# Adaptive-norm transformer block: two gated feed-forward layers around a recurrent mixer

A Trainium2 kernel in Tile, and a series of changes to it. Each change is traced through the code, then its result is given.

The kernel normalises two token streams, applies adaptive scale and shift, and runs a feed-forward layer, a mixer built from a delta-rule and a state-space recurrence, a second feed-forward layer and a final norm. Each weight unit is loaded by DMA into a `raw` tile and split into a high part `hi` on ScalarE and a remainder `lo` on VectorE or GpSimd; `mm3`, or the same three matmuls written out, then accumulates three partial products per block in PSUM. `ffn` walks its 22 blocks in chunks, and each chunk keeps its results in `aH` and `aL` beside `hH`, `hL` and the residual `self.x`, all under the tag `s4`. Every tag has a fixed number of slots, a tile holds its slot until its last access ends, and tracked dependencies on the tiles order the engines.

## The inputs

The reference program's inputs, by name, type and shape:

~~~text
x: float32 [1, 256, 1024]
c: float32 [1, 1024]
ctx: float32 [1, 256, 1024]
c_ctx: float32 [1024]
w_ada: float32 [1, 1024, 9216]
b_ada: float32 [1, 9216]
norm_g: float32 [1, 3, 1024]
ffn_w_gu: float32 [1, 2, 1024, 5632]
ffn_w_down: float32 [1, 2, 2816, 1024]
w_in: float32 [1, 1024, 10848]
gdn_conv_w: float32 [1, 5, 3072]
gdn_A_log: float32 [1, 2, 8]
gdn_dt_bias: float32 [1, 2, 8]
gdn_norm_g: float32 [1, 128]
mb_conv_w: float32 [1, 5, 2560]
mb_conv_b: float32 [1, 2560]
mb_A_log: float32 [1, 2, 32]
mb_dt_bias: float32 [1, 2, 32]
mb_D: float32 [1, 32]
mb_norm_g: float32 [1, 2048]
w_branch_gdn: float32 [1, 1024, 1024]
w_branch_mb: float32 [1, 2048, 1024]
w_out: float32 [1, 1024, 1024]
final_g: float32 [1024]
~~~

## The kernel

This version passes the check below. Parts that the changes do not touch are left out, as marked.

~~~python
from contextlib import ExitStack
import concourse.bass as bass
import concourse.tile as tile
from concourse import mybir
F32 = mybir.dt.float32
F32R = mybir.dt.float32r
AF = mybir.ActivationFunctionType
ALU = mybir.AluOpType
AX = mybir.AxisListType
PSUM = bass.MemoryType.PSUM
DRAM = bass.MemoryType.DRAM
P = 128
D = 1024
KD = 8
NL = 256
NT = 512
FF = 2816
MF = 22
EPS = 1e-6
TF = (2, 3, 0, 1)
TB = (3, 2, 1, 0)
S4 = 18
BANKS = dict(mm=3, tr=2, ch=2, sd=1)
NRAW, NHI, NLO = 3, 3, 3
TAGS = dict(tA=5, tS=3, tL=2, tM=3)
T4 = 2
TC_KW = dict(schedule_with_timeline_sim=True)
CHUNKS = (6, 6, 6, 4)
ADA_PE = [3, 6, 9, 12, 15]
ADA_ORDER = list(range(16))
def body(tc, I, out, dbg=None):
    nc = tc.nc
    with ExitStack() as ctx:
        Kernel(tc, ctx, I, out, dbg).run()
class Ks:
    def __init__(self, kern, nk, n, name, dt=F32R):
        w = min(nk, 1024 // n)
        self.t = [kern.s4([P, w, n], name, dt) for _ in range(-(-nk // w))]
        self.w = w
    def __getitem__(self, k):
        return self.t[k // self.w][:, k % self.w]
class Packed:
    def __init__(self, t):
        self.t = t
    def __getitem__(self, k):
        j = k // 2
        return self.t[j // 2 * 2][:, k % 2, NL * (j % 2):NL * (j % 2) + NL]
class Ring:
    def __init__(self, kern, nslots, name, tag="s4"):
        if tag == "s4":
            t = [kern.s4([P, 2, 512], f"{name}{i}") for i in range(nslots)]
        else:
            t = [kern.tp.tile([P, 2, 512], F32, tag=tag, bufs=nslots, name=f"{name}{i}") for i in range(nslots)]
        self.b = [x[:, j] for x in t for j in range(2)]
        self.i = 0
    def __call__(self, shape=None):
        a = self.b[self.i % len(self.b)]
        self.i += 1
        if shape is None:
            return a
        if len(shape) == 2:
            return a[:, 0:shape[1]]
        return a[:, 0:shape[1] * shape[2]].rearrange("p (a b) -> p a b", a=shape[1])
class Kernel:
    def __init__(self, tc, ctx, I, out, dbg):
        self.tc, self.nc, self.I, self.out = tc, tc.nc, I, out
        self.dbg = dbg or (lambda name, ap: None)
        pool = lambda name, bufs=1, **kw: ctx.enter_context(tc.tile_pool(name=name, bufs=bufs, **kw))
        self.cp = pool("const")
        self.wp = pool("wts")
        self.sp = pool("data")
        self.tp = pool("tmp")
        self.pm = pool("psm", space=PSUM)
        self.ps = pool("pss", space=PSUM)
        self.dp = pool("scr", space=DRAM)
        self.wprio = 2000000
    def const(self, shape, name, dt=F32):
        return self.cp.tile(shape, dt, name=name)
    def load_const(self, name, shape, bcast=False):
        t = self.const(shape, name)
        src = self.I[name]
        self.nc.scalar.dma_start(t, src.to_broadcast(shape) if bcast else src)
        return t
    def s4(self, shape, name, dt=F32):
        return self.sp.tile(shape, dt, tag="s4", bufs=S4, name=name)
    def prio(self, p):
        self.tc.cur_priority = 1000000 * p
    def t4(self, shape, name, dt=F32, bufs=3):
        return self.tp.tile(shape, dt, tag="t4", bufs=T4, name=name)
    def t2(self, shape, name, dt=F32, tag="tA"):
        return self.tp.tile(shape, dt, tag=tag, bufs=TAGS[tag], name=name)
    def mmp(self, shape=(P, 512), name="acc"):
        return self.pm.tile(list(shape), F32, tag="mm", bufs=BANKS["mm"], name=name)
    def smp(self, shape=(P, 512), name="psx", tag="tr"):
        return self.ps.tile(list(shape), F32, tag=tag, bufs=BANKS[tag], name=name)
    def unit(self, src, eng="dve"):
        nc = self.nc
        n = src.shape[-1]
        keep, self.tc.cur_priority = self.tc.cur_priority, self.wprio
        raw = self.raw([P, n], "raw")
        nc.sync.dma_start(raw, src)
        hi = self.wp.tile([P, n], F32R, tag="whi", bufs=NHI, name="whi")
        nc.scalar.copy(hi, raw)
        lo = self.wp.tile([P, n], F32R, tag="wlo", bufs=NLO, name="wlo")
        eng = nc.gpsimd if eng == "pool" else nc.vector
        eng.tensor_tensor(lo, raw, hi.bitcast(F32), op=ALU.subtract)
        self.wprio = self.tc.cur_priority
        self.tc.cur_priority = keep
        return hi, lo
    def raw(self, shape, name):
        return self.wp.tile(shape, F32, tag="raw", bufs=NRAW, name=name)
    def mm3(self, acc, wh, wl, xh, xl, start, stop):
        mm = self.nc.tensor.matmul
        mm(acc, wh, xh, start=start, stop=False)
        mm(acc, wh, xl, start=False, stop=False)
        mm(acc, wl, xh, start=False, stop=stop)
    def run(self):
        self.prio(1)
        self.setup()
        self.ada_first()
        hH, hL = self.norm_h(0, NT)
        bg = self.ada_rest()
        self.ffn(0, hH, hL, NT, bg)
        hH, hL = self.norm_h(1, NT)
        self.mixer(hH, hL)
        hH, hL = self.norm_h(2, NL)
        self.ffn(1, hH, hL, NL, None)
        self.final()
    def setup(self):
        nc, I = self.nc, self.I
        self.x = [Ks(self, KD, NL, "xl", F32), Ks(self, KD, NL, "xc", F32)]
        self.cs = [self.tp.tile([P, D], F32, tag="tt", bufs=3, name="cs") for _ in range(2)]
        for i in range(2):
            nc.sync.dma_start(self.cs[i], I["crow"][:, i].to_broadcast([P, D]))
        cT = self.const([P, KD, 2], "cT")
        nc.scalar.dma_start(cT, I["cT"])
        self.cTs = self.const([P, KD, 2], "cTs")
        nc.scalar.activation(self.cTs, cT, AF.Silu)
        for i in range(2):
            nc.scalar.activation(self.cs[i], self.cs[i], AF.Silu)
        self.junk = self.t4([P, D], "junk")
        for i, n in enumerate(("xl", "xc")):
            for j in range(2):
                nc.scalar.dma_start(self.x[i].t[j], I[n][:, 4 * j:4 * j + 4])
        self.norm_g = self.load_const("norm_g", [P, 3, KD])
        self.b_ada = self.load_const("b_ada", [P, 72])
        ones = self.ones = self.const([P, P], "ones")
        nc.vector.memset(ones, 1.0)
        self.mhalf = self.const([P, 1], "mhalf")
        nc.vector.memset(self.mhalf, -0.5)
        def tri(name, op, sign):
            t = self.const([P, P], name)
            nc.gpsimd.affine_select(out=t, in_=ones, pattern=[[-sign, P]], base=0, channel_multiplier=sign,
                                    compare_op=op, fill=0.0)
            return t
        self.ident = tri("ident", ALU.is_equal, 1)
        self.UT = tri("UT", ALU.is_ge, -1)
        self.LT = tri("LT", ALU.is_ge, 1)
        self.ada = [self.const([P, 72], "ada_l"), self.const([P, 40], "ada_c")]
    def ada_col(self, w, s, t):
        self.nc.vector.tensor_tensor_reduce(
            out=self.junk, in0=w, in1=self.cs[s], scale=1.0, scalar=0.0,
            op0=ALU.mult, op1=ALU.add, accum_out=self.ada[s][:, t:t + 1])
    def ada_first(self):
# ... lines 165 to 168 left out
        for q in range(8):
            w = Ks(self, 2, D, "wada", F32)
            for j in range(2):
                nc.sync.dma_start(w[j], self.I["wada01"][q][:, j])
                m = ADA_ORDER[2 * q + j]
                if m in ADA_PE:
                    i = ADA_PE.index(m)
                    for k in range(KD):
                        nc.tensor.matmul(pa[:, i], w[j][:, k * P:k * P + P], self.cTs[:, k], start=k == 0, stop=k == KD - 1)
                    for s in range(2):
                        nc.vector.tensor_copy(self.ada[s][:, m:m + 1], pa[:, i, s:s + 1])
                else:
                    iv += 1
                    self.ada_col(w[j], 0, m)
                    if iv % 3 == 1 and iv < 10:
                        pr = self.t4([P, D], "adap")
                        nc.gpsimd.tensor_tensor(pr, w[j], self.cs[1], op=ALU.mult)
                        nc.scalar.activation(pr, pr, AF.Copy, accum_out=self.ada[1][:, m:m + 1])
                    else:
                        self.ada_col(w[j], 1, m)
        for s in range(2):
            a = self.ada[s][:, 0:16]
            nc.vector.tensor_tensor(a, a, self.b_ada[:, 0:16], op=ALU.add)
    def ada_rest(self):
        nc = self.nc
        def gen():
            for t in range(16, 72):
                w = self.raw([P, D], "wadat")
                nc.sync.dma_start(w, self.I["wadaT"][t - 16])
                for s in range(2 if t < 40 else 1):
                    self.ada_col(w, s, t)
                if t in (23, 39, 47, 71):
                    lo = {23: 16, 39: 24, 47: 40, 71: 48}[t]
                    for s in range(2 if t < 40 else 1):
                        a = self.ada[s][:, lo:t + 1]
                        nc.vector.tensor_tensor(a, a, self.b_ada[:, lo:t + 1], op=ALU.add)
                yield
        return gen()
    def rsqrt(self, out, in_, scale, eps):
        self.nc.vector.tensor_scalar(out=out, in0=in_, scalar1=scale, scalar2=eps, op0=ALU.mult, op1=ALU.add)
        mh = self.mhalf
        if len(out.shape) == 3:
            mh = mh.rearrange("p (a o) -> p a o", o=1)
        self.nc.gpsimd.tensor_tensor(out, out, mh.to_broadcast(list(out.shape)), op=ALU.pow)
    def rstd_rows(self, n, name):
        nc = self.nc
        acc = self.t2([P, n], "sqa")
        for k in range(KD):
            sq = acc if k == 0 else self.t2([P, n], "sq")
            nc.scalar.activation(sq[:, 0:NL], self.x[0][k], AF.Square)
            if n == NT:
                nc.scalar.activation(sq[:, NL:NT], self.x[1][k], AF.Square)
            if k:
                (nc.vector if k == KD - 1 else nc.gpsimd).tensor_tensor(acc, acc, sq, op=ALU.add)
        nt = n // P
        ps = self.smp([P, nt], "pss", "sd")
        for t in range(nt):
            nc.tensor.matmul(ps[:, t:t + 1], acc[:, t * P:t * P + P], self.ones[:, 0:1], start=True, stop=True)
        r = self.const([P, nt], name)
        self.rsqrt(r, ps, 1.0 / D, EPS)
        pr = self.smp([P, n], "psr", "sd")
        for t in range(nt):
            nc.tensor.matmul(pr[:, t * P:t * P + P], r[:, t:t + 1].to_broadcast([P, P]), self.ident, start=True, stop=True)
        return pr
    def norm_h(self, i, n):
        nc = self.nc
        streams = [(0, 0, NL)] + ([(1, NL, NT)] if n == NT else [])
        r = self.rstd_rows(n, f"rstd{i}")
        if i == 0:
            rp, r = r, self.t2([P, n], "rsb")
            nc.scalar.copy(r, rp)
        sc = []
        for s, a, b in streams:
            g = self.const([P, KD], f"sc{i}{s}")
            c0 = 24 * i + 8
            nc.vector.scalar_tensor_tensor(out=g, in0=self.ada[s][:, c0:c0 + 8], scalar=1.0,
                                           in1=self.norm_g[:, i], op0=ALU.add, op1=ALU.mult)
            sc.append(g)
        hH = Ks(self, KD, n, f"hH{i}")
        hL = Ks(self, KD, n, f"hL{i}")
        if i == 0:
            xn = Ks(self, KD, n, "xn", F32)
            for k in range(KD):
                for s, a, b in streams:
                    (nc.vector if k % 2 else nc.gpsimd).tensor_tensor(xn[k][:, a:b], self.x[s][k], r[:, a:b], op=ALU.mult)
        for k in range(KD):
            t = self.t2([P, n], "ht")
            for (s, a, b), g in zip(streams, sc):
                sh = self.ada[s][:, 24 * i + k:24 * i + k + 1]
                if i == 0:
                    nc.scalar.activation(hH[k][:, a:b], xn[k][:, a:b], AF.Identity, bias=sh, scale=g[:, k:k + 1])
                    nc.vector.tensor_scalar(out=t[:, a:b], in0=xn[k][:, a:b], scalar1=g[:, k:k + 1], scalar2=sh,
                                            op0=ALU.mult, op1=ALU.add)
                    (nc.vector if k % 2 else nc.gpsimd).tensor_tensor(hL[k][:, a:b], t[:, a:b], hH[k].bitcast(F32)[:, a:b], op=ALU.subtract)
                else:
                    nc.vector.scalar_tensor_tensor(out=t[:, a:b], in0=self.x[s][k], scalar=g[:, k:k + 1],
# ... lines 265 to 269 left out
    def ffn(self, i, hH, hL, n, bg):
# ... lines 271 to 275 left out
        m0 = 0
        for ch in CHUNKS:
            aH, aL = Ks(self, ch, n, "aH"), Ks(self, ch, n, "aL")
            for m in range(ch):
                acc = []
                for gu in range(2):
                    wh, wl = self.unit(wgu[2 * (m0 + m) + gu])
                    a = self.mmp([P, n])
                    for k in range(KD):
                        sl = slice(k * P, k * P + P)
                        self.mm3(a, wh[:, sl], wl[:, sl], hH[k], hL[k], k == 0, k == KD - 1)
                    acc.append(a)
                sg = self.t2([P, n], "sg")
# ... lines 289 to 297 left out
            if m0 == 0:
                for s, a, b in streams:
                    g = self.const([P, KD], f"hg{i}{s}")
                    nc.vector.tensor_scalar(out=g, in0=self.ada[s][:, gcol:gcol + 8], scalar1=0.5, scalar2=None,
                                            op0=ALU.mult)
# ... lines 303 to 321 left out
    def final(self):
        nc = self.nc
        fg = self.load_const("final_g", [P, KD])
        r = self.rstd_rows(NL, "rstdf")
        for k in range(KD):
            y = self.t2([P, NL], "y")
            nc.vector.scalar_tensor_tensor(out=y, in0=self.x[0][k], scalar=fg[:, k:k + 1], in1=r,
                                           op0=ALU.mult, op1=ALU.mult)
            nc.sync.dma_start(self.out[:, k], y)
    def proj(self, name, u, hH, hL, n, lo="pool"):
        wh, wl = self.unit(self.I[name][u], lo)
        acc = self.mmp([P, n])
        for k in range(KD):
            sl = slice(k * P, k * P + P)
            self.mm3(acc, wh[:, sl], wl[:, sl], hH[k][:, 0:n], hL[k][:, 0:n], k == 0, k == KD - 1)
        return acc
    def conv_silu(self, acc, n, cw, outt=None, bias=None):
        nc = self.nc
        R = n // 64
# ... lines 341 to 358 left out
    def mixer(self, hH, hL):
        nc, I = self.nc, self.I
        self.hH, self.hL = hH, hL
        self.xsd = self.dp.tile([P, KD, NL], F32, name="xsd")
# ... lines 363 to 395 left out
    def mix_setup(self):
# ... lines 397 to 399 left out
        for b in self.cbuf:
            nc.gpsimd.memset(b, 0.0)
        self.cwg = self.load_const("cwg", [P, 24, 5])
        self.cwm = self.load_const("cwm", [P, 20, 5])
        self.cbias = self.load_const("cbm", [P, 20])
        for t in (self.cwg, self.cwm, self.cbias):
            V.tensor_scalar(out=t, in0=t, scalar1=0.5, scalar2=None, op0=ALU.mult)
        self.alog = self.load_const("alog", [P, 80], True)
        self.mbd = self.load_const("mbD", [P, 32], True)
        self.mbg = self.load_const("mbg", [P, 16])
        self.gng = self.load_const("gng", [P, 1])
        V.tensor_scalar(out=self.gng, in0=self.gng, scalar1=0.5, scalar2=None, op0=ALU.mult)
        dt = lambda shape, name: self.dp.tile(shape, F32, name=name)
        self.gsd = dt([8, 8, P], "gsd")
        self.bsd = dt([8, 4, 2, P], "bsd")
        self.asd = dt([2, 64, P], "asd")
        self.ksc = dt([4, P, 8, P], "ksc")
        self.vsc = dt([4, P, 8, P], "vsc")
        self.xsc = dt([4, P, 2048], "xsc")
        self.gsc = dt([16, P, NL], "gsc")
        self.zAsc = dt([8, P, NL], "zAsc")
        self.zsc = dt([2, 4, P, 512], "zsc")
        self.Lsd = dt([8, 8, P, P], "Lsd")
        self.Tsd = dt([P, 2, 32, 32], "Tsd")
    def abdt(self):
        nc, V, I = self.nc, self.nc.vector, self.I
        hH, hL = self.hH, self.hL
        C = self.const
        raw = self.raw([P, KD, 96], "rawabd")
        nc.sync.dma_start(raw, I["wabd"])
        wh = self.wp.tile([P, KD, 96], F32R, tag="whi", bufs=NHI, name="whabd")
        nc.scalar.copy(wh, raw)
        wl = self.wp.tile([P, KD, 96], F32R, tag="wlo", bufs=NLO, name="wlabd")
        V.tensor_tensor(wl, raw, wh.bitcast(F32), op=ALU.subtract)
        pab = self.smp([P, 4, 96], "pab", "ch")
        mm = nc.tensor.matmul
        for t in range(4):
            sl = slice(t * P, t * P + P)
            for k in range(KD):
                mm(pab[:, t], hH[k][:, sl], wh[:, k], start=k == 0, stop=False)
                mm(pab[:, t], hL[k][:, sl], wh[:, k], start=False, stop=False)
                mm(pab[:, t], hH[k][:, sl], wl[:, k], start=False, stop=k == KD - 1)
        xa = self.t2([P, 4, 96], "xa")
        ab = self.t2([P, 96], "abias")
        nc.scalar.dma_start(ab, I["abias"].to_broadcast([P, 96]))
        V.tensor_tensor(xa, pab, ab.rearrange("p (o c) -> p o c", o=1).to_broadcast([P, 4, 96]), op=ALU.add)
        bt = self.bt = C([P, 4, 16], "bt")
        nc.scalar.activation(bt, xa[:, :, 16:32], AF.Exp, scale=-1.0)
        V.tensor_scalar(out=bt, in0=bt, scalar1=1.0, scalar2=None, op0=ALU.add)
        V.reciprocal(bt, bt)
        nbt = self.nbt = C([P, 4, 16], "nbt")
        V.tensor_scalar(out=nbt, in0=bt, scalar1=-1.0, scalar2=None, op0=ALU.mult)
        sp = C([P, 4, 96], "spl")
        e = self.t2([P, 4, 96], "spe")
        z2 = self.t2([P, 4, 96], "spz")
        V.tensor_scalar(out=e, in0=xa, scalar1=-1.0, scalar2=None, op0=ALU.mult)
        V.tensor_tensor(e, e, xa, op=ALU.min)
        nc.scalar.activation(e, e, AF.Exp)
        V.tensor_scalar(out=sp, in0=e, scalar1=2.0, scalar2=None, op0=ALU.add)
        V.reciprocal(sp, sp)
# ... lines 460 to 483 left out
        pt = self.smp([P, 4, 80], "pto", "ch")
        mm(pt, self.ones, g, start=True, stop=True)
        gt = self.gt = C([P, 4, 80], "gt")
        V.tensor_copy(gt, pt)
# ... lines 488 to 496 left out
        rows = self.t2([16, 4, P], "rows_b")
        pr = self.smp([16, 4, P], "prow", "sd")
        for t in range(4):
            mm(pr[:, t], nbt[:, t], self.ident, start=True, stop=True)
        nc.scalar.copy(rows, pr)
        for d in range(2):
            nc.scalar.dma_start(self.bsd[:, :, d], rows[8 * d:8 * d + 8])
        for d, tri in ((0, self.UT), (1, self.LT)):
            pr = self.smp([8, 4, P], "prow", "sd")
            for t in range(4):
                mm(pr[:, t], g[:, t, 8 * d:8 * d + 8], tri, start=True, stop=True)
            rw = self.t2([8, 4, P], f"rows_g{d}")
            nc.scalar.copy(rw, pr)
            nc.scalar.dma_start(self.gsd.rearrange("h (t d) p -> h t d p", d=2)[:, :, d], rw)
            pr = self.smp([32, 2, P], "prow", "sd")
            for t in range(2):
                mm(pr[:, t], g[:, t, 16 + 32 * d:48 + 32 * d], tri, start=True, stop=True)
# ... lines 514 to 516 left out
    def l2(self, src, n, dst, scale, eps):
        nc, V = self.nc, self.nc.vector
        nt = n // P
        pv = self.smp([P, nt, P], "l2t")
        for t in range(nt):
            nc.tensor.transpose(pv[:, t], src[:, t * P:t * P + P], self.ident)
        sq = self.t2([P, nt, P], "l2q")
        nc.scalar.activation(sq, pv, AF.Square)
        r = self.tp.tile([P, nt], F32, tag="l2r", bufs=2, name="l2r")
        V.tensor_reduce(out=r, in_=sq, op=ALU.add, axis=AX.X)
        self.rsqrt(r, r, scale, eps)
        tok = self.t2([P, nt, P], "l2n")
        V.tensor_tensor(tok, pv, r.rearrange("p (t o) -> p t o", o=1).to_broadcast([P, nt, P]), op=ALU.mult)
        pb = self.smp([P, n], "l2b")
        for t in range(nt):
            nc.tensor.transpose(pb[:, t * P:t * P + P], tok[:, t], self.ident)
        nc.scalar.copy(dst, pb)
        return tok
    def keys(self):
        nc, V = self.nc, self.nc.vector
        kT = self.kT = Ks(self, 8, NT, "kT", F32)
        N = self.N = self.n8([P, 2, 32, 32], "N")
# ... lines 539 to 541 left out
        for h in range(8):
# ... lines 543 to 548 left out
            for d in range(2):
                nc.gpsimd.affine_select(out=gr[:, :, d], in_=gr[:, :, d], pattern=[[0, 4], [-1, P]], base=0, channel_multiplier=1,
                                        compare_op=ALU.is_gt, fill=1e30 if d == 0 else -1e30)
                for t in range(4):
                    u = 8 * d + h
                    nc.scalar.activation(gr[:, t, d], gr[:, t, d], AF.Exp, scale=-1.0 if d == 0 else 1.0,
                                         bias=(self.gc if d == 0 else self.ngc)[:, t, u:u + 1])
            pg = self.smp([P, 4, P], "pg", "sd")
            for t in range(4):
                ts = slice(t * P, t * P + P)
# ... lines 559 to 566 left out
    def decay(self, t, d, flip, E=None):
# ... lines 568 to 571 left out
        if E is None:
            E = self.c4([P, 8, P], "E")
# ... lines 574 to 579 left out
    def c4(self, shape, name, dt=F32):
        return self.tp.tile(shape, dt, tag="c4", bufs=2, name=name)
    @staticmethod
    def bc(ap, n, w):
        return ap.rearrange("p (h o) -> p h o", o=1).to_broadcast([ap.shape[0], n, w])
    @staticmethod
    def rep(ap, n):
        return ap.rearrange("p (o c) -> p o c", o=1).to_broadcast([ap.shape[0], n, ap.shape[1]])
    def n8(self, shape, name):
        return self.sp.tile(shape, F32, tag="n8", bufs=2, name=name)
# ... lines 590 to 602 left out
    def tok_major(self, s, dst, name):
        nc = self.nc
        pv = self.smp([P, 4, P], "ptm")
        for t in range(4):
            nc.tensor.transpose(pv[:, t], s[:, t * P:t * P + P], self.ident)
        xt = self.t2([P, 4, P], name)
        nc.scalar.copy(xt, pv)
        nc.scalar.dma_start(dst, xt)
    def values(self):
        for h in range(8):
            acc = self.proj("wv", h, self.hH, self.hL, NT)
            s = self.conv_silu(acc, NT, self.cwg[:, 16 + h])
            self.tok_major(s, self.vsc[:, :, h].rearrange("t p c -> p t c"), "vt")
    def lat_h(self):
        nc = self.nc
        for i, X in enumerate((self.hH, self.hL)):
            for j in (0, 2):
                dst, src = X.t[j][:, :, NL:NT], X.t[j + 1].bitcast(F32)[:, :, 0:NL]
                if i:
                    nc.vector.tensor_copy(dst, src)
                else:
                    nc.scalar.copy(dst, src)
        self.hH, self.hL = Packed(self.hH.t), Packed(self.hL.t)
    def queries(self):
        qT = self.qT = Ks(self, 8, NL, "qT", F32)
        for h in range(8):
            acc = self.proj("wq", h, self.hH, self.hL, NL)
            s = self.conv_silu(acc, NL, self.cwg[:, h])
            self.l2(s, NL, qT[h], 128.0, 128.0 * EPS)
    def xs_part(self, m0, m1):
        for m in range(m0, m1):
            acc = self.proj("wxs", m, self.hH, self.hL, NT)
            s = self.conv_silu(acc, NT, self.cwm[:, m], None, self.cbias[:, m:m + 1])
            self.tok_major(s, self.xsc[:, :, m * P:m * P + P].rearrange("t p c -> p t c"), "xst")
    def BC_part(self):
        nc = self.nc
        BT = self.BT = self.s4([P, 2, NT], "BT")
        BC = self.s4([P, 1024], "BC")
        CT = self.CT = BC[:, 0:512].rearrange("p (g n) -> p g n", g=2)
        Btok = self.Btok = BC[:, 512:1024].rearrange("p (t g n) -> p t g n", t=2, g=2)
        for gi in range(2):
# ... lines 644 to 646 left out
            for t in range(2):
                nc.tensor.transpose(pv[:, t], BT[:, gi, NL + t * P:NL + t * P + P], self.ident)
            nc.scalar.copy(Btok[:, :, gi], pv)
        self.lat_h()
# ... lines 651 to 653 left out
    def z_gen(self):
        nc, V = self.nc, self.nc.vector
        for cb in range(4):
            accs = [self.mmp([P, 512]) for _ in range(2)]
            for kk in range(4):
                wh, wl = self.unit(self.I["wzB"][4 * cb + kk], "pool")
                for j in range(2):
                    k = 2 * kk + j
                    wsl = slice(512 * j, 512 * j + 512)
                    for t in range(2):
                        sl = slice(t * P, t * P + P)
                        mm = nc.tensor.matmul
                        mm(accs[t], self.hH[k][:, sl], wh[:, wsl], start=k == 0, stop=False)
                        mm(accs[t], self.hH[k][:, sl], wl[:, wsl], start=False, stop=False)
                        mm(accs[t], self.hL[k][:, sl], wh[:, wsl], start=False, stop=k == 7)
            for t in range(2):
# ... lines 670 to 688 left out
    def merge(self, s):
        nc, V = self.nc, self.nc.vector
        tiles = (TF[s], TB[s])
        bt, nbt, bc = self.bt, self.nbt, self.bc
        lo, hi = slice(0, 64), slice(64, 128)
        idl, idh = self.ident[lo, lo], self.ident[hi, hi]
        TT = [self.tp.tile([P, 8, P], F32, tag="tt", bufs=3, name=f"TT{d}") for d in range(2)]
        TD = self.t2([P, 8, 64], "TD", tag="tM")
        V.memset(TT[0][hi, :, lo], 0.0)
        V.memset(TT[1][lo, :, hi], 0.0)
        for r in (0, 64):
            V.memset(TT[1][r:r + 32, :, r + 32:r + 64], 0.0)
            V.memset(TD[r:r + 32, :, 32:64], 0.0)
        Lm = self.tp.tile([P, 16, 96], F32, tag="lm", bufs=1, name="Lm")
        L21, L10 = Lm[:, :, 0:64], Lm[:, :, 64:96]
        q4 = [slice(32 * i, 32 * i + 32) for i in range(4)]
        c2 = [slice(0, 32), slice(32, 64)]
        part = lambda d, q: TD[q4[q], :, c2[q % 2]] if d == 0 else TT[1][q4[q], :, q4[q]]
        for d in range(2):
            t = tiles[d]
            nc.sync.dma_start(L21[hi, 8 * d:8 * d + 8], self.Lsd[:, 2 * t + d, 64:128, 0:64].rearrange("h r c -> r h c"))
            src = self.Tsd.rearrange("(b h j) s r c -> b j s r h c", b=2, h=8)
            for q in range(4):
                nc.sync.dma_start(part(d, q), src[q // 2, 2 * t + d, q % 2])
            for hb in range(2):
                r0 = 64 * hb
                nc.sync.dma_start(L10[q4[2 * hb + 1], 8 * d:8 * d + 8],
                                  self.Lsd[:, 2 * t + d, r0 + 32:r0 + 64, r0:r0 + 32].rearrange("h r c -> r h c"))
        px = self.smp([P, 2, 8, 32], "pTx", "ch")
        pw = self.smp([P, 2, 8, 32], "pTw", "ch")
        B1 = self.t2([P, 2, 8, 32], "TB1", tag="tM")
        for q in (1, 3):
            for d in range(2):
                for h in range(8):
                    nc.tensor.matmul(px[q4[q], d, h], part(d, q)[:, h], self.ident[q4[q], q4[q]], start=True, stop=True)
                V.tensor_tensor(B1[q4[q], d], px[q4[q], d], bc(nbt[q4[q], tiles[d], 8 * d:8 * d + 8], 8, 32), op=ALU.mult)
        for q in (0, 2):
            for d in range(2):
                for h in range(8):
                    nc.tensor.matmul(pw[q4[q], d, h], L10[q4[q + 1], 8 * d + h], B1[q4[q + 1], d, h], start=True, stop=True)
            nc.scalar.copy(B1[q4[q]], pw[q4[q]])
        for q in (0, 2):
            for d in range(2):
                for h in range(8):
                    nc.tensor.matmul(pw[q4[q + 1], d, h], B1[q4[q], d, h], part(d, q)[:, h], start=True, stop=True)
                dst = TD[q4[q + 1], :, c2[0]] if d == 0 else TT[1][q4[q + 1], :, q4[q]]
                nc.scalar.copy(dst, pw[q4[q + 1], d])
        t = tiles[0]
        pa = self.smp([P, 8, 64], "pTa", "ch")
        for h in range(8):
            nc.tensor.matmul(pa[lo, h], TD[lo, h], idl, start=True, stop=True)
            nc.tensor.matmul(pa[hi, h], TD[hi, h], idh, start=True, stop=True)
        for q in (lo, hi):
            V.tensor_tensor(TT[0][q, :, q], pa[q], bc(bt[q, t, 0:8], 8, 64), op=ALU.mult)
        pz = self.smp([P, 8, 64], "pTz", "ch")
        for h in range(8):
            nc.tensor.matmul(pz[lo, h], L21[hi, h], TT[0][hi, h, hi], start=True, stop=True)
        Z = self.t2([P, 8, 64], "Z", tag="tM")
        nc.scalar.copy(Z[lo], pz[lo])
        pu = self.smp([P, 8, 64], "pTu", "ch")
        for h in range(8):
            nc.tensor.matmul(pu[lo, h], TD[lo, h], Z[lo, h], start=True, stop=True)
        V.tensor_tensor(TT[0][lo, :, hi], pu[lo], bc(nbt[lo, t, 0:8], 8, 64), op=ALU.mult)
        t = tiles[1]
        pa = self.smp([P, 8, 64], "pTa", "ch")
# ... lines 754 to 758 left out
        for h in range(8):
            nc.tensor.matmul(pz[lo, h], L21[hi, 8 + h], Wt[hi, h], start=True, stop=True)
        Z = self.t2([P, 8, 64], "Z", tag="tM")
        nc.scalar.copy(Z[lo], pz[lo])
        pu = self.smp([P, 8, 64], "pTu", "ch")
        for h in range(8):
            nc.tensor.matmul(pu[hi, h], Z[lo, h], TT[1][lo, h, lo], start=True, stop=True)
        nc.scalar.activation(TT[1][hi, :, lo], pu[hi], AF.Copy, scale=-1.0)
        return TT
    def chain(self):
        nc, V = self.nc, self.nc.vector
        ch = Ring(self, 2, "ch", "ring")
        S = self.n8([P, 16, P], "S")
        o = self.o = self.n8([P, 2, 8, P], "o")
        kT, qT, bc = self.kT, self.qT, self.bc
        for s in range(4):
            tiles = (TF[s], TB[s])
            lat = s >= 2
            TT = self.merge(s)
            for d in range(2):
                t = tiles[d]
                ts = slice(t * P, t * P + P)
                if lat:
                    E, gr = self.decay(t, d, False)
                    QK = E
                    for q in range(2):
# ... lines 785 to 788 left out
                        V.tensor_tensor(E[:, 4 * q:4 * q + 4], pq, E[:, 4 * q:4 * q + 4], op=ALU.mult)
                    nc.gpsimd.tensor_tensor(E, E, self.rep(self.UT if d == 0 else self.LT, 8), op=ALU.mult)
                    Qi = gr
                    nc.scalar.activation(Qi, gr, AF.Exp)
                    for j in range(2):
                        hs = slice(4 * j, 4 * j + 4)
                        nc.gpsimd.tensor_tensor(Qi[:, hs], Qi[:, hs], qT.t[j][:, :, ts], op=ALU.mult)
                for q in range(2):
                    u0 = 8 * d + 4 * q
# ... lines 798 to 843 left out
    def gdn_out(self):
# ... lines 845 to 849 left out
        for t in range(2):
            sq = self.t4([P, 8, P], "osq")
            nc.scalar.activation(sq, o[:, t], AF.Square)
            V.tensor_reduce(out=rs[:, t], in_=sq, op=ALU.add, axis=AX.X)
        self.rsqrt(rs, rs, 1.0 / 128, EPS)
        for t in range(2):
            V.tensor_tensor(o[:, t], o[:, t], bc(rs[:, t], 8, P), op=ALU.mult)
        for h2 in range(4):
            pv = self.smp([P, 2, NL], "pya", "ch")
            for j in range(2):
                for t in range(2):
                    nc.tensor.transpose(pv[:, j, t * P:t * P + P], o[:, t, 2 * h2 + j], self.ident)
            ya = self.t2([P, 2, NL], "ya")
            j, hs = h2 // 2, slice(2 * (h2 % 2), 2 * (h2 % 2) + 2)
# ... lines 864 to 866 left out
            nc.scalar.copy(yH.t[j][:, hs], ya)
            nc.gpsimd.tensor_tensor(yL.t[j][:, hs], ya, yH.t[j].bitcast(F32)[:, hs], op=ALU.subtract)
        mg = self.mg = Ks(self, 8, NL, "mg", F32)
        for m in range(8):
# ... lines 871 to 874 left out
    def ssd_pre(self):
# ... lines 876 to 893 left out
        nc.scalar.activation(self.ecs, gc[:, 0:2, 16:80], AF.Exp)
        wl = self.wl = cbf[:, 768:832].rearrange("p (a b) -> p a b", a=2)
        egm = self.egm = cbf[:, 832:896].rearrange("p (a b) -> p a b", a=2)
        for d in range(2):
            cs = slice(16 + 32 * d, 48 + 32 * d)
            V.tensor_tensor(wl[:, d], gt[:, d, cs], gc[:, d, cs], op=ALU.subtract)
            V.tensor_copy(egm[:, d], gt[:, d, cs])
        nc.scalar.activation(wl, wl, AF.Exp)
        nc.scalar.activation(egm, egm, AF.Exp)
        for d in range(2):
            V.tensor_tensor(wl[:, d], wl[:, d], dt[:, d, 32 * d:32 * d + 32], op=ALU.mult)
        cbm = self.cbm = cbs.rearrange("p (d t g) l -> p d t g l", d=2, t=2)
        cbo = self.cbo = cbt[:, 0:4].rearrange("p (d g) l -> p d g l", d=2)
        BT, CT = self.BT, self.CT
        for gi in range(2):
            pcb = self.smp([P, 4, P], "pcb", "sd")
            for t in range(2):
                ts = slice(t * P, t * P + P)
# ... lines 912 to 917 left out
    def ssd_half(self, gi, hf):
        nc, V, G = self.nc, self.nc.vector, self.nc.gpsimd
        CT = self.CT
        v3 = lambda ap: ap.rearrange("p (h c) -> p h c", c=64)
# ... lines 922 to 927 left out
        for d in range(2):
            pS = self.smp([P, 512], "pSs", "sd")
            for j in range(2):
                w = self.t2([P, 512], "xw", tag="tS")
# ... lines 932 to 939 left out
        for d in range(2):
            for t in range(2):
# ... lines 942 to 944 left out
                E = self.t4([P, 8, P], "Es")
# ... lines 946 to 950 left out
                V.tensor_tensor(E, E, self.cbm[:, d, t, gi:gi + 1].to_broadcast([P, 8, P]), op=ALU.mult)
                py = self.smp([P, 8, 64], "pyd", "sd")
                for j in range(8):
                    nc.tensor.matmul(py[:, j], E[:, j], xd[:, 64 * j:64 * j + 64], start=True, stop=True)
# ... lines 955 to 1034 left out
def _tiles(w, pairs):
    import numpy as np
    K, M = w.shape
    t = w.reshape(K // 128, 128, M // 128, 128)
    n = len(pairs) // 8
    o = np.empty((n, 128, 8, 128), w.dtype)
    for i, (m, k) in enumerate(pairs):
        o[i // 8, :, i % 8] = t[k, :, m]
    return o.reshape(n, 128, 1024)
def layout(inp):
    import numpy as np
    A = {}
# ... lines 1047 to 1090 left out
def kernel(**inputs):
# ... lines 1092 to 1096 left out
    I = {n: nc.dram_tensor("in_" + n, a.shape, mybir.dt.from_np(a.dtype), kind="ExternalInput").ap()
         for n, a in arrays.items()}
    out = nc.dram_tensor("out_0", (128, 8, 256), F32, kind="ExternalOutput").ap()
# ... lines 1100 to 1105 left out
~~~

## The check

Each version is built for the chip and then run in the instruction-level simulator with its race detector on. The run must end, and the outputs must be finite and agree with the reference within bounds. A version can fail by a data race (a PSUM bank conflict among them), a semaphore race, a deadlock, NaN or inf, wrong values, a read of memory that it has not written, or a refusal by the build. The simulator fills memory that was never written with NaN and refuses most reads of bytes that still belong to an earlier tile. Tile gives a tile its slot at its first write; tiles of one tag take their slots in the order in which the code first writes them, while other ready work may be reordered; a deadlock over slots is found when the kernel is built.

## Change 1, to the kernel above

~~~diff
--- before.py
+++ after.py
@@ -19,13 +19,13 @@
 EPS = 1e-6
 TF = (2, 3, 0, 1)
 TB = (3, 2, 1, 0)
-S4 = 18
+S4 = 19
 BANKS = dict(mm=3, tr=2, ch=2, sd=1)
-NRAW, NHI, NLO = 3, 3, 3
+NRAW, NHI = 5, 3
 TAGS = dict(tA=5, tS=3, tL=2, tM=3)
 T4 = 2
 TC_KW = dict(schedule_with_timeline_sim=True)
-CHUNKS = (6, 6, 6, 4)
+CHUNKS = (8, 8, 6)
 ADA_PE = [3, 6, 9, 12, 15]
 ADA_ORDER = list(range(16))
 def body(tc, I, out, dbg=None):
@@ -101,7 +101,7 @@
         nc.sync.dma_start(raw, src)
         hi = self.wp.tile([P, n], F32R, tag="whi", bufs=NHI, name="whi")
         nc.scalar.copy(hi, raw)
-        lo = self.wp.tile([P, n], F32R, tag="wlo", bufs=NLO, name="wlo")
+        lo = raw.bitcast(F32R)
         eng = nc.gpsimd if eng == "pool" else nc.vector
         eng.tensor_tensor(lo, raw, hi.bitcast(F32), op=ALU.subtract)
         self.wprio = self.tc.cur_priority
@@ -429,7 +429,7 @@
         nc.sync.dma_start(raw, I["wabd"])
         wh = self.wp.tile([P, KD, 96], F32R, tag="whi", bufs=NHI, name="whabd")
         nc.scalar.copy(wh, raw)
-        wl = self.wp.tile([P, KD, 96], F32R, tag="wlo", bufs=NLO, name="wlabd")
+        wl = raw.bitcast(F32R)
         V.tensor_tensor(wl, raw, wh.bitcast(F32), op=ALU.subtract)
         pab = self.smp([P, 4, 96], "pab", "ch")
         mm = nc.tensor.matmul
@@ -720,7 +720,7 @@
         for q in (1, 3):
             for d in range(2):
                 for h in range(8):
-                    nc.tensor.matmul(px[q4[q], d, h], part(d, q)[:, h], self.ident[q4[q], q4[q]], start=True, stop=True)
+                    nc.tensor.transpose(px[q4[q], d, h], part(d, q)[:, h], self.ident[q4[q], q4[q]])
                 V.tensor_tensor(B1[q4[q], d], px[q4[q], d], bc(nbt[q4[q], tiles[d], 8 * d:8 * d + 8], 8, 32), op=ALU.mult)
         for q in (0, 2):
             for d in range(2):
~~~

This change drops the `wlo` tag by writing `lo` and `wl` over `raw`, sets `NRAW` to 5 and `S4` to 19, regroups `CHUNKS` as (8, 8, 6), and makes the `px` matmuls in `merge` transposes. Two things are to be checked: whether `raw` stays intact until every read by `mm3` and `abdt` ends, and whether `s4` holds all tiles live during an eight-block chunk of `ffn`.

`nc.scalar.copy(hi, raw)` reads `raw`, and the subtraction reads `hi.bitcast(F32)`, so it cannot overwrite `raw` before that copy ends. It replaces each element by its own remainder, in `unit` and in `abdt`. `lo` and `wl` are views of the tile, so its slot is held until the last matmul on them. `raw` stays intact until those reads end.

`Ks` packs `1024 // n` blocks per tile. `self.x` at 256 columns takes 2 + 2 tiles; `hH` and `hL` at 512 take 4 + 4. These 12 stay: `mm3` reads `hH` and `hL` in every chunk, and the next `norm_h` reads `self.x`. `aH` and `aL` with `ch = 8` are built ahead of `for m in range(ch)` and carry all blocks out of it, 4 + 4 more. That is 20 tiles for `S4 = 19`.

Blocks 0 to 5 take six slots, and the `aH` tile of blocks 6 and 7 takes the nineteenth. The fourth `aL` tile waits for a slot, the chunk's consumers wait for that tile, and later chunks queue behind it. No slot comes free.

Verdict: it deadlocks.

Result: the version deadlocked.

~~~text
DeadlockException: Deadlock detected!
Tile aL_364 (needed by I-900, InstTensorTensor from kernel.py::294) is waiting for a slot of tag 's4' of pool 'data' (bufs=19); all of that tag's slots are held by aH_357, aH_358, aH_359, aH_360, aL_361, aL_362, aL_363, hH0_273, hH0_274, hH0_275, hH0_276, hL0_277, hL0_278, hL0_279, hL0_280, xc_77, xc_78, xl_75, xl_76.
Tile raw_1157 (needed by I-1158, InstDMACopy from kernel.py::101) is waiting for a slot of tag 'raw' (without tag= or offset=, a tile's tag is its name) of pool 'wts' (bufs=5); all of that tag's slots are held by raw_1029, raw_1061, raw_1093, raw_1125, raw_997.
[cut]
~~~

## Change 2, to the kernel above

~~~diff
--- before.py
+++ after.py
@@ -19,9 +19,9 @@
 EPS = 1e-6
 TF = (2, 3, 0, 1)
 TB = (3, 2, 1, 0)
-S4 = 18
+S4 = 19
 BANKS = dict(mm=3, tr=2, ch=2, sd=1)
-NRAW, NHI, NLO = 3, 3, 3
+NRAW, NHI, NLO = 2, 3, 3
 TAGS = dict(tA=5, tS=3, tL=2, tM=3)
 T4 = 2
 TC_KW = dict(schedule_with_timeline_sim=True)
~~~

This change takes one slot from the `raw` tag, setting `NRAW` to 2, and gives one more to the `s4` tag, setting `S4` to 19. Two things are to be checked: whether every user of `raw`, in `unit`, `ada_rest` and `abdt`, can proceed with at most two such tiles live at once, and whether the pools still fit in SBUF with nineteen `s4` slots.

In `unit`, `raw` is written by `nc.sync.dma_start(raw, src)` and read by `nc.scalar.copy(hi, raw)` and by the subtraction into `lo`; matmuls read only `hi` and `lo`. Those two steps wait for a `whi` and a `wlo` slot, three of each, which earlier units free when their own matmuls end, and those matmuls read no later unit. `ada_rest` reads its tile in one or two `ada_col` calls, and `abdt` by one copy and one subtraction. No user needs a second `raw` tile before it lets the first go, and the tag's tiles are first written in code order, so two slots turn over.

A `raw` tile has at most 1,024 fp32 words per partition, since `KD` times 96 is 768 and a unit is 1,024 wide. `Ks`, `BT` and `BC` ask for at most 1,024 words of an `s4` slot. Each slot is 4 KiB per partition, so 3 + 18 and 2 + 19 slots both come to 84 KiB, and the pools take the same share of SBUF.

Verdict: it passes the check.

Result: the version passed the check.

## Change 3, on top of change 2

~~~diff
--- before.py
+++ after.py
@@ -25,7 +25,7 @@
 TAGS = dict(tA=5, tS=3, tL=2, tM=3)
 T4 = 2
 TC_KW = dict(schedule_with_timeline_sim=True)
-CHUNKS = (6, 6, 6, 4)
+CHUNKS = (8, 8, 6)
 ADA_PE = [3, 6, 9, 12, 15]
 ADA_ORDER = list(range(16))
 def body(tc, I, out, dbg=None):
~~~

This change regroups the 22 blocks of `ffn` from chunks of 6, 6, 6 and 4 into chunks of 8, 8 and 6. Two things are to be checked: whether the nineteen `s4` slots hold `self.x`, `hH`, `hL`, `aH` and `aL` together while an eight-block chunk at `NT` columns is filled, and whether the weight units that each chunk consumes follow the order in which `layout` packs them.

`Ks` gives a tile `w = min(nk, 1024 // n)` blocks: four at 256 columns, two at 512. `self.x` is therefore 2 + 2 tiles, `hH` and `hL` 4 + 4. All 12 outlast the first chunk, because `mm3` reads `hH` and `hL` for every block of every chunk and the next `norm_h` reads `self.x`. `aH` and `aL` are made ahead of `for m in range(ch)` and carry the chunk's blocks out of that loop. With `ch = 8` they need 4 + 4 tiles, so 20 must be live in 19 slots.

Blocks 0 to 5 bring the count to 12 + 6 = 18, and the `aH` tile of blocks 6 and 7 makes 19. The fourth `aL` tile finds none. The seven `aH` and `aL` tiles are held for the chunk's consumers, which need that fourth `aL` tile; `hH` and `hL` are held for later chunks, whose tiles come behind it in the same tag. The circle is closed.

The gate and up units are indexed by `2 * (m0 + m) + gu`, over the same 22 blocks under either grouping, so their order is not what breaks.

Verdict: it deadlocks.

Result: the version deadlocked.

~~~text
DeadlockException: Deadlock detected!
Tile aL_364 (needed by I-914, InstTensorTensor from kernel.py::294) is waiting for a slot of tag 's4' of pool 'data' (bufs=19); all of that tag's slots are held by aH_357, aH_358, aH_359, aH_360, aL_361, aL_362, aL_363, hH0_273, hH0_274, hH0_275, hH0_276, hL0_277, hL0_278, hL0_279, hL0_280, xc_77, xc_78, xl_75, xl_76.
Tile TT0_6361 (needed by I-6364, InstMemset from kernel.py::697) is waiting for a slot of tag 'tt' of pool 'tmp' (bufs=3); all of that tag's slots are held by TT0_6100, TT1_6101, cs_79.
Tile raw_1178 (needed by I-1179, InstDMACopy from kernel.py::101) is waiting for a slot of tag 'raw' (without tag= or offset=, a tile's tag is its name) of pool 'wts' (bufs=2); all of that tag's slots are held by raw_1112, raw_1145.
[cut]
~~~

## Change 4, to the kernel above

~~~diff
--- before.py
+++ after.py
@@ -212,18 +212,15 @@
         self.nc.gpsimd.tensor_tensor(out, out, mh.to_broadcast(list(out.shape)), op=ALU.pow)
     def rstd_rows(self, n, name):
         nc = self.nc
-        acc = self.t2([P, n], "sqa")
+        nt = n // P
+        ps = self.smp([P, nt], "pss", "sd")
         for k in range(KD):
-            sq = acc if k == 0 else self.t2([P, n], "sq")
+            sq = self.t2([P, n], "sq")
             nc.scalar.activation(sq[:, 0:NL], self.x[0][k], AF.Square)
             if n == NT:
                 nc.scalar.activation(sq[:, NL:NT], self.x[1][k], AF.Square)
-            if k:
-                (nc.vector if k == KD - 1 else nc.gpsimd).tensor_tensor(acc, acc, sq, op=ALU.add)
-        nt = n // P
-        ps = self.smp([P, nt], "pss", "sd")
-        for t in range(nt):
-            nc.tensor.matmul(ps[:, t:t + 1], acc[:, t * P:t * P + P], self.ones[:, 0:1], start=True, stop=True)
+            for t in range(nt):
+                nc.tensor.matmul(ps[:, t:t + 1], sq[:, t * P:t * P + P], self.ones[:, 0:1], start=k + t == 0, stop=k == KD - 1 and t == nt - 1)
         r = self.const([P, nt], name)
         self.rsqrt(r, ps, 1.0 / D, EPS)
         pr = self.smp([P, n], "psr", "sd")
~~~

This change removes the running sum `acc` from `rstd_rows` and lets TensorE accumulate the eight `sq` tiles in `ps`, with `start` set only on the first matmul. Two things are to be checked: whether every column of `ps` is overwritten at `k == 0` and accumulated afterwards under that single `start`, and whether the one `sd` bank can be held by `ps` across the whole loop without blocking its own release.

`ps` is `[P, nt]`, with `nt` 4 or 2, in one bank. Each matmul has a 128-column slice of `sq` as stationary operand, so it writes one column on all 128 partitions. The Trainium skill's page "PSUM — Partial Sum Buffer" states that the flagged first matmul clears the written bits of its whole bank over the quadrants it writes, here all four, and that a matmul without the flag overwrites where the bit is clear and adds where it is set. Accesses to one bank of a tile keep code order, so `k + t == 0` goes first, the other columns overwrite at `k == 0`, and all add for `k` from 1 to 7.

`ps` takes the `sd` bank at that first matmul. Until `rsqrt` reads it, the loop needs `self.x`, the five `tA` slots, ScalarE and TensorE; each `sq` is released after its `nt` matmuls. No line of the loop asks for `sd`, and earlier `sd` tiles are first written before `ps`. The next one, `psr`, is computed from `r`, which `rsqrt` makes from `ps`, so the bank is released first.

Verdict: it passes the check.

Result: the version passed the check.

## Change 5, to the kernel above

~~~diff
--- before.py
+++ after.py
@@ -25,7 +25,7 @@
 TAGS = dict(tA=5, tS=3, tL=2, tM=3)
 T4 = 2
 TC_KW = dict(schedule_with_timeline_sim=True)
-CHUNKS = (6, 6, 6, 4)
+CHUNKS = (8, 8, 6)
 ADA_PE = [3, 6, 9, 12, 15]
 ADA_ORDER = list(range(16))
 def body(tc, I, out, dbg=None):
@@ -101,7 +101,7 @@
         nc.sync.dma_start(raw, src)
         hi = self.wp.tile([P, n], F32R, tag="whi", bufs=NHI, name="whi")
         nc.scalar.copy(hi, raw)
-        lo = self.wp.tile([P, n], F32R, tag="wlo", bufs=NLO, name="wlo")
+        lo = raw.bitcast(F32R)
         eng = nc.gpsimd if eng == "pool" else nc.vector
         eng.tensor_tensor(lo, raw, hi.bitcast(F32), op=ALU.subtract)
         self.wprio = self.tc.cur_priority
@@ -429,7 +429,7 @@
         nc.sync.dma_start(raw, I["wabd"])
         wh = self.wp.tile([P, KD, 96], F32R, tag="whi", bufs=NHI, name="whabd")
         nc.scalar.copy(wh, raw)
-        wl = self.wp.tile([P, KD, 96], F32R, tag="wlo", bufs=NLO, name="wlabd")
+        wl = raw.bitcast(F32R)
         V.tensor_tensor(wl, raw, wh.bitcast(F32), op=ALU.subtract)
         pab = self.smp([P, 4, 96], "pab", "ch")
         mm = nc.tensor.matmul
@@ -720,7 +720,7 @@
         for q in (1, 3):
             for d in range(2):
                 for h in range(8):
-                    nc.tensor.matmul(px[q4[q], d, h], part(d, q)[:, h], self.ident[q4[q], q4[q]], start=True, stop=True)
+                    nc.tensor.transpose(px[q4[q], d, h], part(d, q)[:, h], self.ident[q4[q], q4[q]])
                 V.tensor_tensor(B1[q4[q], d], px[q4[q], d], bc(nbt[q4[q], tiles[d], 8 * d:8 * d + 8], 8, 32), op=ALU.mult)
         for q in (0, 2):
             for d in range(2):
~~~

This change writes `lo` and `wl` over `raw` in place of `wlo` tiles, regroups `CHUNKS` as (8, 8, 6) with `S4` kept at 18, and turns the `px` matmuls in `merge` into transposes. Two things are to be checked: whether eighteen `s4` slots cover all tiles live in an eight-block chunk at `NT` columns, and whether three `raw` slots suffice when each is held until its matmuls end.

`Ks` puts `1024 // n` blocks in a tile. `self.x` has 256 columns and takes 2 + 2 slots; `hH` and `hL` have 512 and take 4 + 4. `self.x` is read again by the next `norm_h`, and `hH` and `hL` by `mm3` in all three chunks, so 12 of the 18 slots are fixed. `aH` and `aL` are built before `for m in range(ch)` for all `ch = 8` blocks, 4 + 4 tiles, which makes 20.

Blocks 0 to 5 fill three `aH` and three `aL` tiles, and 12 + 6 = 18 uses every slot. Block 6 then needs the fourth `aH` tile. The six tiles are held for the chunk's consumers, which need blocks 6 and 7; the other 12 are held for later chunks and later norms, which come after this chunk. Nothing can release a slot.

A unit's `raw` slot is now held until its matmuls on `lo` end. Those read no later unit, so three slots do not themselves form a circle; `s4` does.

Verdict: it deadlocks.

Result: the version deadlocked.

~~~text
DeadlockException: Deadlock detected!
Tile aH_360 (needed by I-899, InstTensorCopy from kernel.py::293) is waiting for a slot of tag 's4' of pool 'data' (bufs=18); all of that tag's slots are held by aH_357, aH_358, aH_359, aL_361, aL_362, aL_363, hH0_273, hH0_274, hH0_275, hH0_276, hL0_277, hL0_278, hL0_279, hL0_280, xc_77, xc_78, xl_75, xl_76.
Tile raw_1093 (needed by I-1094, InstDMACopy from kernel.py::101) is waiting for a slot of tag 'raw' (without tag= or offset=, a tile's tag is its name) of pool 'wts' (bufs=3); all of that tag's slots are held by raw_1029, raw_1061, raw_997.
Tile TT0_6234 (needed by I-6237, InstMemset from kernel.py::697) is waiting for a slot of tag 'tt' of pool 'tmp' (bufs=3); all of that tag's slots are held by TT0_5973, TT1_5974, cs_79.
[cut]
~~~
